# A change to a kernel

A Trainium2 kernel in raw Bass. Each change is traced through the code before it is run; then its result is given, and at the end why.

## The inputs

From the reference program:

~~~python
D_MODEL = 1024
BATCH = 1
SEQ = 512
DEPTH = 2
DEC_BATCH = 8
DEC_SEQ = 1
PAST_LEN = 256
PAGE_SIZE = 128
N_HEADS = 16
HEAD_DIM = D_MODEL // N_HEADS
N_KV = 4
HPG = N_HEADS // N_KV
N_BRANCH = 3
CMP_BLOCK = 32
CMP_HIDDEN = HEAD_DIM
SEL_BLOCK = 64
TOP_N = 16
WINDOW = 512
N_BUCKETS = 32
MAX_EXACT = N_BUCKETS // 2
MAX_DISTANCE = 1024
CONV_W = 3
D_FF = 256 * ((8 * D_MODEL // 3 + 255) // 256)
N_A = DEPTH // 2
N_B = DEPTH - N_A
Q_BLOCK = 32
EPS = 1e-6
kernel_name = 'yoco_shortconv_nsa_decoder_step'
_drawn_inputs = setup_inputs
def setup_inputs(seed: int = 0) -> dict:
    key = jax.random.key(seed)
    ks = iter(jax.random.split(key, 40))
    D = D_MODEL
    def nrm(shape, scale):
        return jax.random.normal(next(ks), shape, jnp.float32) * scale
    n_pages = PAST_LEN // PAGE_SIZE
    n_used = DEC_BATCH * n_pages
    n_pool = n_used + n_used // 4
    win_buf = min(WINDOW, PAST_LEN)
    return {
        'x_prompt': nrm((BATCH, SEQ, D), 1.0),
        'x_sample': nrm((DEC_BATCH, DEC_SEQ, D), 1.0),
        'c_prompt': nrm((BATCH, D), 1.0),
        'c_sample': nrm((DEC_BATCH, D), 1.0),
        'cache_kv': nrm((n_pool, PAGE_SIZE, 4, N_KV, HEAD_DIM), 1.0),
        'cache_win': nrm((DEC_BATCH, win_buf, 2, N_KV, HEAD_DIM), 1.0),
        'state_conv_a': nrm((N_A, DEC_BATCH, CONV_W - 1, D), 1.0),
        'state_ffn_conv': nrm((DEPTH, DEC_BATCH, CONV_W - 1, 2 * D_FF), 1.0),
        'page_table': jax.random.permutation(next(ks), n_pool)[:n_used].reshape(DEC_BATCH, n_pages).astype(jnp.int32),
        'mod_w': nrm((DEPTH, 2, D, 3 * D), 0.5 * D ** -0.5),
        'mod_b': nrm((DEPTH, 2, 3 * D), 0.01),
        'norm_g': 1.0 + nrm((DEPTH, 4, D), 0.05),
        'a_w_in': nrm((N_A, D, 3 * D), D ** -0.5),
        'a_conv_w': nrm((N_A, CONV_W, D), CONV_W ** -0.5),
        'a_conv_b': nrm((N_A, D), 0.01),
        'a_w_out': nrm((N_A, D, D), D ** -0.5),
        'kv_mod_w': nrm((D, 2 * D), 0.5 * D ** -0.5),
        'kv_mod_b': nrm((2 * D,), 0.01),
        'kv_norm_g': 1.0 + nrm((D,), 0.05),
        'w_kv': nrm((D, 6 * N_KV * HEAD_DIM), D ** -0.5),
        'cmp_pe': nrm((2, CMP_BLOCK, HEAD_DIM), 0.1),
        'cmp_w1': nrm((2, CMP_BLOCK * HEAD_DIM, CMP_HIDDEN), (CMP_BLOCK * HEAD_DIM) ** -0.5),
        'cmp_w2': nrm((2, CMP_HIDDEN, HEAD_DIM), CMP_HIDDEN ** -0.5),
        'b_w_qg': nrm((N_B, D, N_HEADS * HEAD_DIM + N_BRANCH * N_HEADS), D ** -0.5),
        'b_w_out': nrm((N_B, N_HEADS * HEAD_DIM, D), (N_HEADS * HEAD_DIM) ** -0.5),
        'rel_bias': nrm((N_BUCKETS, N_HEADS), 0.5),
        'ffn_w_up': nrm((DEPTH, D, 2 * D_FF), D ** -0.5),
        'ffn_conv_w': nrm((DEPTH, CONV_W, 2 * D_FF), CONV_W ** -0.5),
        'ffn_conv_b': nrm((DEPTH, 2 * D_FF), 0.01),
        'ffn_w_down': nrm((DEPTH, D_FF, D), D_FF ** -0.5),
    }
def setup_inputs(seed=0):
    import zlib
    import numpy as np
    out = dict(_drawn_inputs(seed))
    spreads = {}
    factors = {'a_conv_b': 8.0, 'kv_mod_b': 4.819, 'ffn_conv_b': 8.0}
    for name, (base, spread) in spreads.items():
        noise = np.random.default_rng([zlib.crc32(name.encode()), seed]).standard_normal(out[name].shape)
        drawn = base * np.exp(spread * noise) if base else spread * noise
        out[name] = jnp.asarray(drawn.astype(out[name].dtype))
    for name, factor in factors.items():
        out[name] = (out[name] * factor).astype(out[name].dtype)
    return out
~~~

## The kernel

This version passes the check below. Parts that the changes do not touch are left out, as marked.

~~~python
import math
from contextlib import ExitStack
import numpy as np
import concourse.bass as bass
from concourse import mybir
D = 1024
NP = 512
NS = 8
NT = NP + NS
HALF = NT // 2
KT = D // 128
FF = 2816
FT = FF // 128
FH = FT // 2
NC9 = NS + 1
# ... lines 16 to 20 left out
PSO = 512 - HALF
# ... lines 22 to 25 left out
R_C, R_XS = 2304, 2432
PT_TILES = 20
UNITS = [("mix_in", 24), ("mix_out", 8), ("up00", 22), ("down00", 8), ("up01", 22), ("down01", 8),
         ("kv", 12), ("q", 8), ("attn_out", 8), ("up10", 22), ("down10", 8), ("up11", 22), ("down11", 8)]
UBASE, _n = {}, 0
for _name, _c in UNITS:
    UBASE[_name] = _n
    _n += _c
KV_SLOTS = [0, 1, 3, 5, 2, 4]
MODS = ([(0, c, z) for c, z in enumerate(("z2", "z0", "z1", "z2", "z0", "z1"))]
# ... lines 36 to 58 left out
def constants():
    ident = np.eye(128, dtype=np.float32)
# ... lines 61 to 82 left out
def decoder_step(nc, A, O):
# ... lines 84 to 88 left out
    AX = mybir.AxisListType
    ctx = ExitStack()
    with ctx:
# ... lines 92 to 100 left out
        def keep(name, *shape, dt=f32):
            return place(name, shape, dt)[0]
        x = keep("x", 128, KT, NT)
        o, o_at = place("o", (128, KT, NT))
        h_hi, h_at = place("h_hi", (128, KT, NT), f32r)
        h_lo = keep("h_lo", 128, KT, NT, dt=f32r)
# ... lines 107 to 110 left out
        PT = keep("PT", 128, PT_TILES * 128)
        modT = keep("modT", 128, 4 * len(MODS), NC9)
        ident = keep("ident", 128, 128)
        ones = keep("ones", 128, 128)
# ... lines 115 to 118 left out
        tab = keep("tab", 33, 16)
        tabr = keep("tabr", 32, 128)
        tabp = keep("tabp", 33, 16)
        sca = keep("sca", 128, KT, NS)
        scf = keep("scf", 128, 2, 2 * FT, NS)
        up10 = keep("up10", 128, 10, 2 * FT)
# ... lines 125 to 130 stand in the diff
        sq = keep("sq", 128, NT)
        sqt = [keep(f"sqt{s}", 128, NT) for s in range(2)]
# ... lines 133 to 138 stand in the diff
        z_at = at[0]
        def layer(start):
            pos = [start]
            def put(name, *shape, dt=f32):
                t, off = place(name, shape, dt, pos[0])
                pos[0] += (int(np.prod(shape[1:])) * 4 + 31) // 32 * 32
# ... lines 145 to 155 left out
        mw = {}
        for where, start, count in (("z", z_at, 3), ("h", h_at, 2), ("w", w_at, 2)):
# ... lines 158 to 242 left out
        pu = [ctx.enter_context(nc.psum_tensor(f"pu{s}", [128, 1024], f32)) for s in range(2)]
        pn = ctx.enter_context(nc.psum_tensor("pn", [128, 1024], f32))
        pm = [ctx.enter_context(nc.psum_tensor(f"pm{s}", [128, 512], f32))[:, :] for s in range(2)]
        prod = [p[:, PSO:PSO + NT] for p in pu]
        pnb = [pn[:, 0:512], pn[:, 512:1024]]
        def mod_places(q):
            k, c, _ = MODS[q]
            if k == 2 and c >= 4:
                out, tr = pu[0][:, 512 * (q % 2):512 * (q % 2) + 512], pu[1][:, 512 * (q % 2):512 * (q % 2) + 512]
            elif k in (0, 1, 3) and c >= 4:
# ... lines 253 to 260 stand in the diff
        def sem(name):
            if name not in sems:
                sems[name] = ctx.enter_context(nc.semaphore(name))
            return sems[name]
        def PTv(row, n):
            return PT[:, row:row + n]
        def site(k):
            b0 = 24 * k
            return modT[:, b0:b0 + 8, :], modT[:, b0 + 8:b0 + 16, :], modT[:, b0 + 16:b0 + 24, :] if k < 4 else None
        def turns(e, count, body, first=False):
# ... lines 271 to 274 left out
        def hold(e, semaphore, value):
            e.wait_ge(semaphore, value)
            e.sem_inc(S["passed"], 1)
        class Chain:
# ... lines 279 to 285 left out
            def link(self, ins):
                self.mark(ins)
                self.settle()
# ... lines 289 to 300 left out
        names = """passed consts_in tables_in x_in tr_done tr_taken_a tr_taken_v ones_set tab_set prep_done
            lines_out mod_in_z0 mod_in_z1 mod_in_z2 mod_in_h0 mod_in_h1 mod_in_w0 mod_in_w1 mod_done mod_row mod_t mod_kept
            w_landed0 w_landed1 w_hi_ready w_lo_ready unit_done out_taken
            sq_ready sq_added norm_done rs_ready rstd_ready
# ... lines 305 to 311 stand in the diff
            H_in0 H_in1 H_in2 H_in3 head_used q_in_sb
# ... lines 313 to 317 left out
        S = {n: sem(n) for n in names}
# ... lines 319 to 339 left out
        def _(sp):
# ... lines 341 to 346 left out
            for row, src in ((R_MODB, A["mod_b"].rearrange("l s (t c) -> (l s t) c", c=128)),
# ... lines 348 to 360 left out
                while k < n:
                    t, p = divmod(row + k, 128)
                    full = (n - k) // 128 if p == 0 else 0
# ... lines 364 to 374 left out
            def mod_weights(q):
                k, c, where = MODS[q]
# ... lines 377 to 379 left out
                src = w_kvm if k == 4 else w_mod[k]
# ... lines 381 to 439 left out
            for c in range(2):
                def cached(i, first):
                    for s in range(4):
                        if not (first and c == 0):
                            hold(sp, S["page_tr"], 8 * c + 4 * i + s - 3)
                        for g in range(2):
                            v = sp.value_load(pti[0:1, bass.ds(8 * i + 2 * s + g, 1)], min_val=0, max_val=19)
                            src = A["cache_kv"][bass.ds(v, 1), :, c].rearrange("o p g d -> (o p) (g d)")
# ... lines 448 to 474 left out
            def bias_lines(T):
                gp, it = divmod(T, 2)
                for u in range(2):
                    for f in range(2):
# ... lines 479 to 481 left out
                        row = 8 * gp + 4 * f + 2 * it + u
                        src = bass.AP(lines_d.tensor, row * 1024 + 385, [[1, 128], [1, 512]])
# ... lines 484 to 498 left out
            for part, done, ld in (("k", "sk_tr", kld), ("v", "sv_done", vld)):
# ... lines 500 to 503 left out
                def cached_rows(i, first):
                    for s in range(4):
                        if not first:
                            hold(sp, S[done], 4 * i + s - 3)
                        for g in range(2):
                            v = sp.value_load(pti[0:1, bass.ds(8 * i + 2 * s + g, 1)], min_val=0, max_val=19)
                            src = A["cache_kv"][bass.ds(v, 1), :, 2 + kv].rearrange("o p g d -> (o p) (g d)")
                            sp.dma_start(ld[s][:, g, :], src).then_inc(S[f"s{part}_in{s}"], 16)
                        src = A["cache_win"][bass.ds(4 * i + s, 1), :, kv].rearrange("o (g p) h d -> (o p) g (h d)", p=128)
# ... lines 513 to 540 left out
        def _(pe):
            mm = nc.tensor.matmul
# ... lines 543 to 564 left out
            for c in range(2):
                t = group[0]
                pe.wait_ge(S["tr_taken_a" if t % 2 == 0 else "tr_taken_v"], (t - 4) // 2 + 1)
                mm(banks[t % 4][0:16, :], tab[:, :], line[:, 512 * c:512 * c + 512], start=True, stop=True)\
# ... lines 569 to 581 stand in the diff
                pe.wait_ge(S[f"mod_in_{where}"], 16 * (use + 1))
# ... lines 583 to 589 stand in the diff
                row, tr = mod_places(q)[1:]
                pe.wait_ge(S["mod_row"], q + 1)
# ... lines 592 to 621 stand in the diff
                pe.wait_ge(S["w_lo_ready"], n + 1)
                if slot is None:
                    slot = s
                    if not (isinstance(n, int) and n < 2):
                        pe.wait_ge(S["out_taken"], n - 1)
                else:
                    pe.wait_ge(S["out_taken"], n)
                kk = KOF[phase]
                for k in range(kk):
                    for name, value in waits:
                        pe.wait_ge(S[name], value + k)
# ... lines 633 to 639 left out
                last.then_inc(S["unit_done"], 1)
            def phase(name, hi, lo, waits=(), extra=None):
                def body(i, first):
                    for u in range(2):
                        unit(name, i, u, hi, lo, waits=waits if first and u == 0 else ())
                    if first and extra is not None:
                        extra()
                turns(pe, dict(UNITS)[name] // 2, body, first=True)
# ... lines 648 to 653 stand in the diff
                    mod_transpose(gates)
                    mod_transpose(gates + 1)
                for hh in range(2):
                    if hh == 0:
                        phase(f"up{l}0", h_hi, h_lo, waits=[("hlo_ready", 9 * q + 2)], extra=gate_transposes)
                    else:
                        phase(f"up{l}1", h_hi, h_lo)
                    phase(f"down{l}{hh}", act_hi, act_lo, waits=[("act_lo_done", FH * (2 * l + hh) + 1)])
# ... lines 662 to 689 left out
            tiles = [okv[:, m, :] for m in range(8)] + [kT[:, m, :] for m in range(4)]
# ... lines 691 to 947 left out
        def _(act):
            fn = nc.scalar.activation
            banks = [pnb[0], pnb[1], pm[0], pm[1]]
            def split_hi(phase, i, s, first=False):
                w_wait(act, phase, i, s)
                if not first:
                    act.wait_ge(S["unit_done"], UBASE[phase] + 2 * i + s - 1)
                k = KOF[phase]
                fn(w_hi[s][:, 0:k, :], w_raw[s][:, 0:k, :], ACT.Copy).then_inc(S["w_hi_ready"], 1)
            def rows(first, last):
                for q in range(first, last):
                    out, row, _ = mod_places(q)
                    act.wait_ge(S["mod_done"], q + 1)
# ... lines 961 to 985 stand in the diff
                act.wait_ge(S["tr_done"], t + 1)
# ... lines 987 to 993 left out
                else:
                    i, kk = divmod(t - 5, 2)
                    last = fn(x[:, 4 * kk:4 * kk + 4, 128 * i:128 * i + 128], bank.rearrange("p (k c) -> p k c", k=4), ACT.Copy)
                last.then_inc(S["tr_taken_a"], 1)
            act.wait_ge(S["tr_done"], 15)
            fn(lrow[:, 512:1024], banks[2][0:16, :], ACT.Copy).then_inc(S["tr_taken_a"], 1)
# ... lines 1000 to 1006 stand in the diff
            act.wait_ge(S["lines_out"], 16)
            split_hi("mix_in", 0, 0, first=True)
            split_hi("mix_in", 0, 1, first=True)
            sh, s_, _ = site(0)
            affine(0, s_, sh)
            def mix_in(i, first, last_turn=False):
                for u in range(6):
                    j, part = 2 * i + u // 3, u % 3
                    n = 6 * i + u
                    act.wait_ge(S["unit_done"], n + 1)
                    if not (first and u < 3):
                        act.wait_ge(S["z_made" if part < 2 else "mixed"], j)
                    fn((sg, yb[0], af)[part][:, :], prod[u % 2], ACT.Copy).then_inc(S["out_taken"], 1)
# ... lines 1020 to 1028 left out
            def split_next(i, u):
# ... lines 1030 to 1032 left out
                act.wait_ge(S["unit_done"], 2 * k + s - 1)
                fn(w_hi[s][:, 0:KT, :], w_raw[s][:, 0:KT, :], ACT.Copy).then_inc(S["w_hi_ready"], 1)
            act.wait_ge(S["hlo_ready"], 9)
# ... lines 1036 to 1040 left out
                act.dma_start(O["new_ffn_conv_sample"][l, :, 0, :], A["state_ffn_conv"][l, :, 1, :]).then_inc(S["win_out"], 16)
            act.dma_start(O["new_conv_a_sample"][0, :, 0, :], A["state_conv_a"][0, :, 1, :]).then_inc(S["win_out"], 16)
# ... lines 1043 to 1049 stand in the diff
                def body(i, first, last_turn=False):
# ... lines 1051 to 1060 stand in the diff
                            split_hi(name, i + 1, s)
                        elif m is None and name in NEXT:
# ... lines 1063 to 1072 stand in the diff
                        for s in range(2):
                            split_hi(NEXT[name], 0, s)
                body(0, True)
                with act.Fori(1, 3) as i:
                    body(i, False)
                body(3, False, last_turn=True)
            def up_phase(name, half):
                def body(i, first, last_turn=False):
                    for s in range(2):
                        n = UBASE[name] + 2 * i + s
                        act.wait_ge(S["unit_done"], n + 1)
# ... lines 1084 to 1103 left out
            def ffn(l, q):
                sh, s_, _ = site(2 * l + 1)
                affine(q, s_, sh, gates=MOD_AT[2 * l + 1] + 4)
                if l == 1:
                    act.wait_ge(S["ub_zero"], 2)
# ... lines 1109 to 1115 stand in the diff
                    act.wait_ge(S["s_out"], 16 * 5)
                fn(st[:, 0:4, :], pm[0][0:88, :].rearrange("p (a c) -> p a c", a=4), ACT.Copy)
                fn(st[:, 4, :], pm[1][0:88, 0:128], ACT.Copy).then_inc(S["s_taken"], 1)
                act.wait_ge(S["s_taken"], 2 + l)
                act.dma_start(O["new_ffn_conv_prompt"][l, 0].rearrange("j (t c) -> (j t) c", c=128), st[:, 0, :])\
                   .then_inc(S["s_out"], 16)
                for f in range(2):
# ... lines 1123 to 1147 stand in the diff
                for s in range(2):
                    m = 2 * c + s
                    act.wait_ge(S["unit_done"], UBASE["kv"] + m + 1)
                    dst = okv[:, m, :] if m < 8 else kT[:, m - 8, :]
                    if m == 8:
                        act.wait_ge(S["hlo_ready"], 27)
                    fn(dst, prod[s], ACT.Copy).then_inc(S["out_taken"], 1)
                    if c < 5:
                        split_hi("kv", c + 1, s)
            for n in range(15):
# ... lines 1158 to 1161 left out
                if n < 12:
                    dst, src = kvt[:, n % 4, 512 * (n // 4):512 * (n // 4) + 512], banks[t % 4]
                else:
                    dst, src = kvs[:, 512 * (n - 12):512 * (n - 12) + 512], banks[t % 4][0:NS, :]
# ... lines 1166 to 1220 left out
                fn(q_tile[:, :], prod[0], ACT.Copy, scale=0.125).then_inc(S["out_taken"], 1)
# ... lines 1222 to 1297 left out
            for n in range(8):
# ... lines 1299 to 1301 left out
                fn(h_hi[:, 4 * kk:4 * kk + 4, 128 * i:128 * i + 128], bank.rearrange("p (t c) -> p t c", t=4), ACT.Copy)\
                    .then_inc(S["oh_ready"], 1)
            act.wait_ge(S["oS_done"], 1)
# ... lines 1305 to 1315 stand in the diff
            for n in range(10):
                act.wait_ge(S["y_tr"], n + 1)
                if n < 8:
# ... lines 1319 to 1321 left out
                    fn(yt[i % 2][:, 512 * (n % 2):512 * (n % 2) + 512], banks[n % 4], ACT.Copy).then_inc(S["y_kept"], 1)
                else:
                    fn(yts[:, 512 * (n % 2):512 * (n % 2) + 512], banks[n % 4][0:NS, :], ACT.Copy).then_inc(S["y_kept"], 1)
            act.wait_ge(S["win_out"], 16 * 11)
            act.wait_ge(S["kvp_out"], 16 * 4)
            act.wait_ge(S["s_out"], 16 * 8)
        @block.vector
        def _(dve):
            v = nc.vector
            banks = [pnb[0], pnb[1], pm[0], pm[1]]
# ... lines 1332 to 1343 stand in the diff
                bank = banks[t % 4]
# ... lines 1345 to 1368 left out
            v.tensor_copy(st_z[0:1, 0:1], ones[0:1, 0:1]).then_inc(S["prep_done"], 1)
            def mods(first, last):
                for q in range(first, last):
                    dve.wait_ge(S["mod_t"], q + 1)
                    ft = 24 * MODS[q][0] + 4 * MODS[q][1]
                    v.tensor_tensor(modT[:, ft:ft + 4, :], mod_places(q)[2].rearrange("p (t r) -> p t r", t=4),
                                    wide(PT[:, ft:ft + 4], NC9), ALU.add).then_inc(S["mod_kept"], 1)
            def norm_scale(k, kept):
                s_ = site(k)[1]
                dve.wait_ge(S["mod_kept"], kept)
                ch.link(v.scalar_tensor_tensor(s_, s_, 1.0, wide(PTv(R_NG + 16 * k, 8) if k < 4 else PTv(R_KVG, 8), NC9),
                                               ALU.add, ALU.mult))
            def norm_gate(k, kept):
# ... lines 1382 to 1409 stand in the diff
                for k in range(KT):
# ... lines 1411 to 1416 stand in the diff
                ch.mark(v.tensor_tensor(y[:, NP:NT], y[:, NP:NT], history_term, ALU.add))
                ch.link(v.scalar_tensor_tensor(y[:, 0:NP], u[:, 1:1 + NP], w[1], y[:, 0:NP], ALU.mult, ALU.add))
                return v.scalar_tensor_tensor(y[:, 0:NP], u[:, 0:NP], w[0], y[:, 0:NP], ALU.mult, ALU.add)
# ... lines 1420 to 1440 left out
            def mix(i, first):
                for e in range(2):
# ... lines 1443 to 1455 left out
                    dve.wait_ge(S["out_taken"], 6 * i + 3 * e + 3)
                    if first and e == 0:
                        dve.wait_ge(S["hlo_ready"], 9)
                        mods(4, 6)
                    else:
                        dve.wait_ge(S["mix_lo"], j)
                    v.tensor_tensor(hf[0][:, :], yb[1][:, :], af[:, :], ALU.mult).then_inc(S["mixed"], 1)
                    split_lo(6 * i + 3 * e + 4, e % 2, KT)
# ... lines 1464 to 1474 stand in the diff
                def body(i, first, last=False):
                    j = FH * half + i
                    for s in range(2):
                        n = UBASE[f"up{l}{half_l}"] + 2 * i + s
                        dve.wait_ge(S["out_taken"], n + 1)
# ... lines 1480 to 1495 left out
                ch.turns(FH, 6, body, first=(half_l == 0), last=True)
# ... lines 1497 to 1505 stand in the diff
                    body(i, False)
                body(3, False, True)
            def ffn(l, q):
                sh, s_, _ = site(2 * l + 1)
                modulate(q, s_, sh)
                ffn_pairs(l, 2 * l, 0)
                out_splits(f"down{l}0")
                ffn_pairs(l, 2 * l + 1, 1)
# ... lines 1514 to 1524 stand in the diff
            dve.wait_ge(S["w_lo_ready"], UBASE["kv"] + 2)
# ... lines 1526 to 1528 left out
            for n in range(15):
# ... lines 1530 to 1533 left out
                if n < 12:
                    dst, src = kvt[:, n % 4, 512 * (n // 4):512 * (n // 4) + 512], banks[t % 4]
                else:
                    dst, src = kvs[:, 512 * (n - 12):512 * (n - 12) + 512], banks[t % 4][0:NS, :]
# ... lines 1538 to 1563 left out
            def bias(step):
# ... lines 1565 to 1598 left out
            def gather(step):
# ... lines 1600 to 1608 left out
                dst = Oacc[:, i, bass.ds(64 * (8 * gp + 4 * it + 2 * u + f), 64)]
# ... lines 1610 to 1612 left out
                else:
                    ins = v.scalar_tensor_tensor(dst, O_, c, dst, ALU.mult, ALU.add)
# ... lines 1615 to 1634 left out
            rows = sc[:, :, :, :].rearrange("p i e n -> p (i e) n")
# ... lines 1636 to 1658 left out
            for n in range(8):
                i, g = divmod(n, 2)
                dve.wait_ge(S["c_out"], n + 1)
                dst = Oacc[:, i, 512 * g:512 * g + 512]
# ... lines 1663 to 1693 left out
            for n in range(8):
# ... lines 1695 to 1697 left out
                v.tensor_tensor(h_lo[:, 4 * kk:4 * kk + 4, 128 * i:128 * i + 128], bank,
                                h_hi[:, 4 * kk:4 * kk + 4, 128 * i:128 * i + 128].bitcast(f32), ALU.subtract)\
# ... lines 1700 to 1702 left out
            v.tensor_tensor(h_lo[:, :, NP:NT], oS[:, :, :], h_hi[:, :, NP:NT].bitcast(f32), ALU.subtract)\
# ... lines 1704 to 1714 stand in the diff
            mean(7)
            update(3, site(3)[2])
        @block.gpsimd
        def _(pool):
# ... lines 1719 to 1724 left out
            def add_square(m, k, s, first):
                pool.wait_ge(S["sq_ready"], 8 * m + k + 1)
                if first:
                    if m > 0:
                        pool.wait_ge(S["norm_done"], m)
                    g.tensor_copy(sq[:, :], sqt[s][:, :]).then_inc(S["sq_added"], 1)
# ... lines 1731 to 1747 stand in the diff
            last.then_inc(S["ub_zero"], 1)
            def mix(i, first, last_turn=False):
# ... lines 1750 to 1763 left out
            mix(3, False, last_turn=True)
            def out_phase(name, m):
                if name == "attn_out":
                    split_lo(name, 0, 0)
# ... lines 1768 to 1774 stand in the diff
                body(0, True)
                with pool.Fori(1, 3) as i:
                    body(i, False)
                body(3, False, last_turn=True)
            def up_phase(name, half, half_l):
                def body(i, first, last_turn=False):
                    j = FH * half + i
                    for s in range(2):
                        pool.wait_ge(S["out_taken"], UBASE[name] + 2 * i + s + 1)
                        g.tensor_copy(up10[:, :, bass.ds(FH * half_l + i + FT * s, 1)].rearrange("p t o -> p (t o)"),
                                      ub[s][:, NP:NP + 10]).then_inc(S["up10_kept"], 1)
                    pool.wait_ge(S["act_hi_done"], j + 1)
                    g.tensor_tensor(act_lo[:, bass.ds(i, 1), :].rearrange("p o n -> p (o n)"), af[:, :],
                                    act_hi[:, bass.ds(i, 1), :].rearrange("p o n -> p (o n)").bitcast(f32), ALU.subtract)\
                        .then_inc(S["act_lo_done"], 1)
                body(0, True)
                with pool.Fori(1, FH - 1) as i:
# ... lines 1792 to 1808 stand in the diff
            for c in range(2):
                pool.wait_ge(S["out_taken"], UBASE["q"])
                pool.wait_ge(S["unit_done"], UBASE["q"])
                if c == 1:
# ... lines 1813 to 1819 stand in the diff
                for u in range(2):
                    split_lo("q", T + 1, u)
            pool.wait_ge(S["unit_done"], UBASE["attn_out"])
# ... lines 1823 to 1825 left out
            pool.wait_ge(S["q_set"], 1)
# ... lines 1827 to 1834 stand in the diff
            ffn(1, 4)
# ... lines 1836 to 1843 left out
def kernel(**inputs):
# ... lines 1845 to 1851 left out
    for name in _INS + list(tables):
        a = _np.ascontiguousarray(inputs[name] if name in inputs else tables[name])
        arrays[f"in_{name}"] = a
        ins[name] = nc.dram_tensor(f"in_{name}", a.shape, _mybir.dt.from_np(a.dtype), kind="ExternalInput").ap()
# ... lines 1856 to 1860 left out
~~~

## The check

Each version is built for the chip and then run in the instruction-level simulator with its race detector on. The run must end, and the outputs must be finite and agree with the reference within bounds. A version can fail by a data race, a semaphore race, a deadlock, NaN or inf, wrong values, a read of memory that it has not written, or a refusal by the build. The simulator fills memory that was never written with NaN and refuses most reads of bytes that still belong to an earlier tile.

## Change 1, to the kernel above

~~~diff
--- before.py
+++ after.py
@@ -125,6 +125,7 @@
         z10 = keep("z10", 128, 10, KT)
         zflag = keep("zflag", 128, 1)
         hemb = keep("hemb", 128, 1)
+        sel9 = keep("sel9", 128, NC9)
         pti = keep("pti", 1, 16, dt=i32)
         n_at = at[0]
         rstd = keep("rstd", 128, NT)
@@ -133,6 +134,7 @@
         nt = [keep(f"nt{s}", 128, NT) for s in range(2)]
         hf = [keep(f"hf{s}", 128, NT) for s in range(2)]
         n_end = at[0]
+        hfs = [hf[0], hf[1], sq]
         ts = keep("ts", 128, KT, NS)
         st = keep("st", 88, 5, 128)
         st_z = keep("st_z", 80, 128)
@@ -253,8 +255,8 @@
                 out, tr = pm[q % 2], pnb[q % 2]
             else:
                 out, tr = pu[q % 2][:, 0:512], pu[q % 2][:, 512:1024]
-            row = (nt if k in (0, 2) else hf if k == 4 or c < 4 else sqt)[q % 2][0:NC9, 0:512]
-            return out[0:NC9, :], row, tr[:, 0:4 * NC9]
+            row = (nt if k in (0, 2) else hf if k == 4 or c < 4 else sqt)[q % 2][:, 0:512]
+            return out, row, tr[:, 0:4 * NC9]
         lines_d = nc.dram_tensor("lines_d", [16, 1024], f32).ap()
         gates_d = nc.dram_tensor("gates_d", [8, 48], f32).ap()
         sems = {}
@@ -305,7 +307,7 @@
             t_ready hf_ready hhi_ready hlo_ready x_updated dve_seq
             z_made mixed mix_hi mix_lo z10_kept ub_zero
             conv_done silu_done af_ready act_hi_done act_lo_done up10_kept
-            half_added s_tr s_taken s_out
+            s_tr s_taken s_out
             pe_in cmpw_in pages_in0 pages_in1 pages_in2 pages_in3
             w1_zero page_tr page_rows rt_rest hid_done hid_act hid_lin hid_tanh cmp_done cmp_kept pe_tr line_in
             cb_done cb_kept gate_w_in wg_hi_s wg_lo_s g_done g_tr g_kept g_sent g_back g_rt
@@ -569,13 +571,23 @@
                     .then_inc(S["tr_done"], 1)
                 group[0] += 1
             def norm_sum(m):
-                pe.wait_ge(S["sq_added"], 8 * (m + 1))
-                if m == 0:
-                    pe.wait_ge(S["ones_set"], 1)
-                for hh in range(2):
-                    last = mm(pn[:, PSO + HALF * hh:PSO + HALF * (hh + 1)], ones[:, :], sq[:, HALF * hh:HALF * (hh + 1)],
-                              start=True, stop=True)
-                last.then_inc(S["norm_done"], 1)
+                for src, name, value in ((sq, "sq_added", 8 * m + 7), (sqt[1], "sq_ready", 8 * m + 8)):
+                    pe.wait_ge(S[name], value)
+                    for hh in range(2):
+                        last = mm(pn[:, PSO + HALF * hh:PSO + HALF * (hh + 1)], ones[:, :], src[:, HALF * hh:HALF * (hh + 1)],
+                                  start=(src is sq), stop=(src is not sq))
+                        if src is not sq:
+                            last.then_inc(S["norm_done" if hh else "sq_added"], 1)
+            def norm_tiles(m, tiles):
+                for k in tiles:
+                    pe.wait_ge(S["sq_ready"], 8 * m + k + 1)
+                    for hh in range(2):
+                        last = mm(pn[:, PSO + HALF * hh:PSO + HALF * (hh + 1)], ones[:, :], o[:, k, HALF * hh:HALF * (hh + 1)],
+                                  start=(k == 0), stop=(k == KT - 1))
+                        if hh == 0:
+                            last.then_inc(S["sq_added"], 1)
+                        elif k == KT - 1:
+                            last.then_inc(S["norm_done"], 1)
             def mod_product(q, tiles=range(KT)):
                 where = MODS[q][2]
                 use = sum(1 for m in MODS[:q] if m[2] == where)
@@ -583,7 +595,9 @@
                 if q >= 2:
                     pe.wait_ge(S["mod_row"], q - 1)
                 for k in tiles:
-                    last = mm(mod_places(q)[0], PT[:, R_C + k:R_C + 72:8], mw[where][:, k, :], start=(k == 0), stop=(k == KT - 1))
+                    j = k % 4
+                    last = mm(mod_places(q)[0][32 * j:32 * j + 32, :], PT[:, R_C + k:R_C + k + 249:8], mw[where][:, k, :],
+                              start=(k < 4), stop=(k >= 4))
                 if k == KT - 1:
                     last.then_inc(S["mod_done"], 1)
             def mod_transpose(q):
@@ -592,30 +606,31 @@
                 if q >= 2:
                     pe.wait_ge(S["mod_kept"], q - 1)
                 for t in range(4):
-                    last = nc.tensor.transpose(tr[:, NC9 * t:NC9 * t + NC9], row[:, 128 * t:128 * t + 128],
-                                               ident[0:NC9, 0:NC9])
+                    last = mm(tr[:, NC9 * t:NC9 * t + NC9], row[:, 128 * t:128 * t + 128], sel9[:, :], start=True, stop=True)
                 last.then_inc(S["mod_t"], 1)
             def mod_pair(q):
                 for step in (mod_product, mod_transpose):
                     step(q)
                     step(q + 1)
             def mod_boundary(q, m, extra=None):
-                mod_product(q, range(KT // 2))
+                mod_product(q)
                 norm_sum(m)
-                mod_product(q, range(KT // 2, KT))
+                mod_product(q + 1)
+                mod_transpose(q)
+                mod_product(q + 2)
+                mod_transpose(q + 1)
                 if extra is not None:
                     extra()
-                for r in range(q + 1, q + 3):
-                    mod_product(r)
-                    mod_transpose(r - 1)
-                norm_sum(m + 1)
+                mod_product(q + 3)
                 mod_transpose(q + 2)
-                mod_product(q + 3)
+                norm_tiles(m + 1, range(4))
                 mod_transpose(q + 3)
+                norm_tiles(m + 1, range(4, KT))
             pe.wait_ge(S["tr_taken_a"], 8)
             pe.wait_ge(S["tr_taken_v"], 7)
             mod_pair(0)
-            norm_sum(0)
+            pe.wait_ge(S["ones_set"], 1)
+            norm_tiles(0, range(KT))
             mod_pair(2)
             def unit(phase, i, s, hi, lo, slot=None, waits=()):
                 n = UBASE[phase] + 2 * i + s
@@ -648,6 +663,7 @@
             def ffn(l, q):
                 gates = MOD_AT[2 * l + 1] + 4
                 pe.wait_ge(S["rs_ready"], 4 * l + 3)
+                pe.wait_ge(S["s_taken"], 1 + l)
                 mod_product(gates)
                 mod_product(gates + 1)
                 def gate_transposes():
@@ -961,25 +977,27 @@
                     if q >= 2:
                         act.wait_ge(S["mod_t"], q - 1)
                     fn(row, out, ACT.Copy).then_inc(S["mod_row"], 1)
-            def squares(m, tiles, waits, between={}):
+            def squares(m, waits, between={}):
                 for k in range(KT):
                     for name, value in waits(k):
                         act.wait_ge(S[name], value)
-                    if 8 * m + k >= 2:
-                        act.wait_ge(S["sq_added"], 8 * m + k - 1)
-                    fn(sqt[k % 2][:, :], tiles[:, k, :], ACT.Square).then_inc(S["sq_ready"], 1)
+                    fn(o[:, k, :], x[:, k, :], ACT.Square).then_inc(S["sq_ready"], 1)
                     if k in between:
                         rows(between[k], between[k] + 1)
             def root(m):
                 act.wait_ge(S["rs_ready"], m + 1)
                 fn(rstd[:, :], rstd[:, :], ACT.Sqrt).then_inc(S["rstd_ready"], 1)
             def affine(q, scale, shift, gates=None):
-                for k in range(KT):
-                    act.wait_ge(S["t_ready"], 8 * q + k + 1)
-                    if 8 * q + k >= 2:
-                        act.wait_ge(S["hlo_ready"], 9 * ((8 * q + k - 2) // 8) + (8 * q + k - 2) % 8 + 2)
-                    fn(hf[k % 2][:, 0:NP], nt[k % 2][:, 0:NP], ACT.Identity, bias=shift[:, k, 0:1], scale=scale[:, k, 0:1])\
-                        .then_inc(S["hf_ready"], 1)
+                for k in range(KT + 1):
+                    if k < KT:
+                        act.wait_ge(S["t_ready"], 8 * q + k + 1)
+                        if 8 * q + k >= 3:
+                            act.wait_ge(S["hlo_ready"], 9 * ((8 * q + k - 3) // 8) + (8 * q + k - 3) % 8 + 2)
+                        fn(hfs[k % 3][:, 0:NP], nt[k % 2][:, 0:NP], ACT.Identity, bias=shift[:, k, 0:1], scale=scale[:, k, 0:1])\
+                            .then_inc(S["hf_ready"], 1)
+                    if k > 0:
+                        act.wait_ge(S["hf_ready"], 8 * q + k)
+                        fn(h_hi[:, k - 1, 0:NP], hfs[(k - 1) % 3][:, 0:NP], ACT.Copy).then_inc(S["hhi_ready"], 1)
                     if gates is not None and k in (4, 7):
                         rows(gates + k // 7, gates + k // 7 + 1)
             for t in range(0, 13, 2):
@@ -1000,7 +1018,7 @@
             act.wait_ge(S["tr_taken_a"], 8)
             act.wait_ge(S["tr_taken_v"], 7)
             act.dma_start(lines_d, lrow[:, :]).then_inc(S["lines_out"], 16)
-            squares(0, x, lambda k: [("prep_done", 1)] if k == 0 else [])
+            squares(0, lambda k: [("prep_done", 1)] if k == 0 else [])
             rows(0, 2)
             root(0)
             rows(2, 4)
@@ -1043,7 +1061,7 @@
             with act.Fori(1, 3) as i:
                 mix_in(i, False)
             mix_in(3, False, last_turn=True)
-            def out_phase(name, m, second=False, halves=0):
+            def out_phase(name, m, second=False):
                 if name == "attn_out":
                     split_hi(name, 0, 0)
                     split_hi(name, 0, 1)
@@ -1051,10 +1069,7 @@
                     for s in range(2):
                         n, k = UBASE[name] + 2 * i + s, 2 * i + s
                         act.wait_ge(S["unit_done"], n + 1)
-                        if second:
-                            act.wait_ge(S["half_added"], 8 * halves + k)
-                            fn(nt[0][:, :], prod[s], ACT.Copy).then_inc(S["out_taken"], 1)
-                        else:
+                        if not second:
                             act.sem_inc(S["passed"], 1)
                             fn(o[:, bass.ds(k, 1), :].rearrange("p a n -> p (a n)"), prod[s], ACT.Copy).then_inc(S["out_taken"], 1)
                         if not last_turn:
@@ -1063,10 +1078,7 @@
                             split_hi(NEXT[name], 0, s)
                         if m is not None:
                             act.wait_ge(S["sq_added"], 8 * m + k - 1)
-                            if second:
-                                hold(act, S["half_added"], 8 * halves + k + 1)
-                            else:
-                                hold(act, S["out_taken"], n + 1)
+                            hold(act, S["out_taken"], n + 1)
                             fn(sqt[s][:, :], o[:, bass.ds(k, 1), :].rearrange("p a n -> p (a n)"), ACT.Square)\
                                 .then_inc(S["sq_ready"], 1)
                     if last_turn and m is not None and name in NEXT:
@@ -1109,7 +1121,7 @@
                 up_phase(f"up{l}0", 2 * l)
                 out_phase(f"down{l}0", None)
                 up_phase(f"up{l}1", 2 * l + 1)
-                out_phase(f"down{l}1", 4 * l + 3, second=True, halves=l)
+                out_phase(f"down{l}1", 4 * l + 3, second=True)
             def history_out(l):
                 act.wait_ge(S["s_tr"], 2 + l)
                 if l == 1:
@@ -1123,25 +1135,25 @@
                     dst = O["new_ffn_conv_sample"][l, :, 1, :].rearrange("(a f) (t c) -> f t a c", f=2, c=128)
                     act.dma_start(dst[f], st[44 * f:44 * f + 44, 1:5, :]).then_inc(S["s_out"], 16)
             out_phase("mix_out", 1)
+            rows(6, 8)
+            root(1)
+            rows(8, 9)
+            squares(2, lambda k: [("x_updated", k + 2)], between={1: 9})
             act.wait_ge(S["s_tr"], 1)
             fn(st_z[:, :], pm[0][0:80, 0:128], ACT.Copy).then_inc(S["s_taken"], 1)
+            root(2)
             act.wait_ge(S["s_taken"], 1)
             act.dma_start(O["new_conv_a_prompt"][0, 0].rearrange("j (t c) -> (j t) c", c=128), st_z[0:16, :])\
                .then_inc(S["s_out"], 16)
             act.dma_start(O["new_conv_a_sample"][0, :, 1, :].rearrange("b (t c) -> b t c", c=128), st_z[16:80, :])\
                .then_inc(S["s_out"], 16)
-            root(1)
-            rows(6, 7)
-            squares(2, x, lambda k: [("x_updated", k + 2)], between={1: 7, 6: 8})
-            root(2)
-            rows(9, 10)
             ffn(0, 1)
+            rows(12, 14)
             root(3)
-            rows(12, 13)
+            rows(14, 15)
+            squares(4, lambda k: [("x_updated", 9 + k + 2)], between={1: 15})
+            root(4)
             history_out(0)
-            squares(4, x, lambda k: [("x_updated", 9 + k + 2)], between={1: 13, 6: 14})
-            root(4)
-            rows(15, 16)
             sh, s_, _ = site(4)
             affine(2, s_, sh)
             for c in range(6):
@@ -1305,11 +1317,11 @@
             fn(h_hi[:, :, NP:NT], oS[:, :, :], ACT.Copy).then_inc(S["oh_ready"], 1)
             act.wait_ge(S["olo_ready"], 9)
             out_phase("attn_out", 5)
+            rows(22, 24)
             root(5)
-            rows(22, 23)
-            squares(6, x, lambda k: [("x_updated", 18 + k + 2)], between={1: 23, 6: 24})
+            rows(24, 25)
+            squares(6, lambda k: [("x_updated", 18 + k + 2)], between={1: 25})
             root(6)
-            rows(25, 26)
             ffn(1, 4)
             root(7)
             history_out(1)
@@ -1332,12 +1344,15 @@
             ch = Chain(dve, S["dve_seq"])
             def wide(ap, n):
                 return ap.unsqueeze(2).to_broadcast([ap.shape[0], ap.shape[1], n])
+            v.memset(PT[:, R_C + 72:R_XS], 0.0)
+            v.memset(PT[:, R_XS + 64:PT_TILES * 128], 0.0)
             v.memset(ones[:, :], 1.0).then_inc(S["ones_set"], 1)
             v.memset(tab[32:33, :], 1.0).then_inc(S["tab_set"], 1)
             dve.wait_ge(S["consts_in"], 16 * 8)
             dve.wait_ge(S["tab_set"], 1)
             v.tensor_copy(tabp[:, :].rearrange("t (g q f) -> t g q f", g=2, q=4),
                           tab[:, :].rearrange("t (g f q) -> t g q f", g=2, f=2))
+            v.tensor_reduce(sel9[:, :], ident[:, :].rearrange("p (j r) -> p r j", j=4)[:, 0:NC9, :], AX.X, ALU.add)
             v.tensor_copy(tabr[:, :].rearrange("t (h b) -> t h b", b=NS), wide(tab[0:32, :], NS))
             for t in range(1, 15, 2):
                 dve.wait_ge(S["tr_done"], t + 1)
@@ -1382,28 +1397,31 @@
                 gate = site(k)[2]
                 dve.wait_ge(S["mod_kept"], kept)
                 ch.link(v.tensor_tensor(gate, gate, wide(PTv(R_NG + 16 * k + 8, 8), NC9), ALU.mult))
-            def mean(m):
+            def mean(m, during=None):
                 dve.wait_ge(S["norm_done"], m + 1)
                 ch.link(v.tensor_scalar(rstd[:, :], pn[:, PSO:PSO + NT], 1.0 / D, EPS, ALU.mult, ALU.add))
                 v.reciprocal(rstd[:, :], rstd[:, :]).then_inc(S["rs_ready"], 1)
+                if during is not None:
+                    mods(during, during + 1)
                 dve.wait_ge(S["rstd_ready"], m + 1)
             rs_s = rstd[:, NP:NT].unsqueeze(1).to_broadcast([128, KT, NS])
             def modulate(q, scale, shift):
-                if q > 0:
-                    dve.wait_ge(S["hlo_ready"], 9 * q)
                 ch.link(v.tensor_tensor(ts[:, :, :], x[:, :, NP:NT], rs_s, ALU.mult))
                 ch.link(v.tensor_tensor(ts[:, :, :], ts[:, :, :], scale[:, :, 1:NC9], ALU.mult))
                 ch.link(v.tensor_tensor(ts[:, :, :], ts[:, :, :], shift[:, :, 1:NC9], ALU.add))
-                v.tensor_copy(h_hi[:, :, NP:NT], ts[:, :, :]).then_inc(S["hhi_ready"], 1)
+                ch.link(v.tensor_copy(h_hi[:, :, NP:NT], ts[:, :, :]))
+                v.tensor_tensor(h_lo[:, :, NP:NT], ts[:, :, :], h_hi[:, :, NP:NT].bitcast(f32), ALU.subtract)\
+                    .then_inc(S["hlo_ready"], 1)
                 for k in range(KT + 1):
                     if k < KT:
                         if 8 * q + k >= 2:
                             dve.wait_ge(S["hf_ready"], 8 * q + k - 1)
                         v.tensor_tensor(nt[k % 2][:, 0:NP], x[:, k, 0:NP], rstd[:, 0:NP], ALU.mult).then_inc(S["t_ready"], 1)
                     if k > 0:
-                        dve.wait_ge(S["hf_ready"], 8 * q + k)
-                        v.tensor_copy(h_hi[:, k - 1, 0:NP], hf[(k - 1) % 2][:, 0:NP]).then_inc(S["hhi_ready"], 1)
-            def update(p, gate):
+                        dve.wait_ge(S["hhi_ready"], 8 * q + k)
+                        v.tensor_tensor(h_lo[:, k - 1, 0:NP], hfs[(k - 1) % 3][:, 0:NP], h_hi[:, k - 1, 0:NP].bitcast(f32),
+                                        ALU.subtract).then_inc(S["hlo_ready"], 1)
+            def update(p, gate, kept={}):
                 ch.link(v.tensor_tensor(ts[:, :, :], o[:, :, NP:NT], rs_s, ALU.mult))
                 ch.link(v.tensor_tensor(ts[:, :, :], ts[:, :, :], gate[:, :, 1:NC9], ALU.mult))
                 v.tensor_tensor(x[:, :, NP:NT], x[:, :, NP:NT], ts[:, :, :], ALU.add).then_inc(S["x_updated"], 1)
@@ -1411,6 +1429,8 @@
                     ch.link(v.tensor_tensor(nt[k % 2][:, 0:NP], o[:, k, 0:NP], rstd[:, 0:NP], ALU.mult))
                     v.scalar_tensor_tensor(x[:, k, 0:NP], nt[k % 2][:, 0:NP], gate[:, k, 0:1], x[:, k, 0:NP], ALU.mult, ALU.add)\
                      .then_inc(S["x_updated"], 1)
+                    if k in kept:
+                        mods(kept[k], kept[k] + 1)
                 dve.wait_ge(S["x_updated"], 9 * (p + 1))
             def conv(y, u, w, b, history_term):
                 ch.link(v.tensor_scalar(y[:, :], u[:, 2:2 + NT], w[2], b, ALU.mult, ALU.add))
@@ -1464,11 +1484,9 @@
             ch.turns(4, 10, mix, first=True)
             out_splits("mix_out")
             norm_gate(0, 6)
-            mean(1)
-            update(0, site(0)[2])
-            mods(6, 9)
+            mean(1, during=6)
+            update(0, site(0)[2], kept={1: 7, 3: 8, 6: 9})
             mean(2)
-            mods(9, 10)
             norm_scale(1, 10)
             def ffn_pairs(l, half, half_l):
                 gates = MOD_AT[2 * l + 1] + 4
@@ -1497,9 +1515,9 @@
             def add_halves(l):
                 def body(i, first, last=False):
                     for s in range(2):
-                        dve.wait_ge(S["out_taken"], UBASE[f"down{l}1"] + 2 * i + s + 1)
+                        dve.wait_ge(S["unit_done"], UBASE[f"down{l}1"] + 2 * i + s + 1)
                         ok = o[:, bass.ds(2 * i + s, 1), :].rearrange("p a n -> p (a n)")
-                        v.tensor_tensor(ok, ok, nt[0][:, :], ALU.add).then_inc(S["half_added"], 1)
+                        v.tensor_tensor(ok, ok, prod[s], ALU.add).then_inc(S["out_taken"], 1)
                         if not last:
                             split_lo(UBASE[f"down{l}1"] + 2 * i + 2 + s, s, FH)
                 with dve.Fori(0, 3) as i:
@@ -1514,11 +1532,9 @@
                 add_halves(l)
             ffn(0, 1)
             norm_gate(1, 12)
-            mean(3)
-            update(1, site(1)[2])
-            mods(12, 15)
+            mean(3, during=12)
+            update(1, site(1)[2], kept={1: 13, 3: 14, 6: 15})
             mean(4)
-            mods(15, 16)
             norm_scale(4, 16)
             sh, s_, _ = site(4)
             modulate(2, s_, sh)
@@ -1704,11 +1720,9 @@
                 .then_inc(S["olo_ready"], 1)
             out_splits("attn_out")
             norm_gate(2, 22)
-            mean(5)
-            update(2, site(2)[2])
-            mods(22, 25)
+            mean(5, during=22)
+            update(2, site(2)[2], kept={1: 23, 3: 24, 6: 25})
             mean(6)
-            mods(25, 26)
             norm_scale(3, 26)
             ffn(1, 4)
             norm_gate(3, 28)
@@ -1731,17 +1745,6 @@
                 else:
                     pool.wait_ge(S["sq_added"], 8 * m + k)
                     g.tensor_tensor(sq[:, :], sq[:, :], sqt[s][:, :], ALU.add).then_inc(S["sq_added"], 1)
-            def trail(q):
-                for k in range(KT + 1):
-                    pool.wait_ge(S["hhi_ready"], 9 * q + k + 1)
-                    if k == 0:
-                        dst, full, hi = h_lo[:, :, NP:NT], ts[:, :, :], h_hi[:, :, NP:NT]
-                    else:
-                        dst, full, hi = h_lo[:, k - 1, 0:NP], hf[(k - 1) % 2][:, 0:NP], h_hi[:, k - 1, 0:NP]
-                    g.tensor_tensor(dst, full, hi.bitcast(f32), ALU.subtract).then_inc(S["hlo_ready"], 1)
-            for k in range(KT):
-                add_square(0, k, k % 2, k == 0)
-            trail(0)
             pool.wait_ge(S["mod_done"], 4)
             for s in range(2):
                 last = g.memset(ub[s][:, 0:2], 0.0)
@@ -1768,7 +1771,8 @@
                     split_lo(name, 0, 1)
                 def body(i, first, last_turn=False):
                     for s in range(2):
-                        add_square(m, 2 * i + s, s, first and s == 0)
+                        if not (last_turn and s == 1):
+                            add_square(m, 2 * i + s, s, first and s == 0)
                     if last_turn and name in NEXT:
                         for s in range(2):
                             split_lo(NEXT[name], 0, s)
@@ -1792,17 +1796,11 @@
                     body(i, False)
                 body(FH - 1, False, last_turn=True)
             def ffn(l, q):
-                trail(q)
                 up_phase(f"up{l}0", 2 * l, 0)
                 up_phase(f"up{l}1", 2 * l + 1, 1)
                 out_phase(f"down{l}1", 4 * l + 3)
             out_phase("mix_out", 1)
-            for k in range(KT):
-                add_square(2, k, k % 2, k == 0)
             ffn(0, 1)
-            for k in range(KT):
-                add_square(4, k, k % 2, k == 0)
-            trail(2)
             pool.wait_ge(S["unit_done"], UBASE["kv"] + 1)
             g.memset(w1b[:, :, :], 0.0)
             g.memset(w2b[:, :, :], 0.0).then_inc(S["w1_zero"], 1)
@@ -1813,7 +1811,6 @@
                     pool.wait_ge(S["hid_done"], 1)
                 for gp in range(2):
                     g.tensor_copy(RT[:, gp, 0:NP], okv[:, 2 * c + gp, 0:NP]).then_inc(S["rt_rest"], 1)
-            trail(3)
             split_lo("q", 0, 0)
             split_lo("q", 0, 1)
             for T in range(3):
@@ -1827,8 +1824,6 @@
             pool.wait_ge(S["c_out"], 8)
             g.memset(pTm[:, :, :], 0.0).then_inc(S["p_zero"], 1)
             out_phase("attn_out", 5)
-            for k in range(KT):
-                add_square(6, k, k % 2, k == 0)
             for s in range(2):
                 last = g.memset(ub[s][:, 0:2], 0.0)
             last.then_inc(S["ub_zero"], 1)
~~~

### Trace

1. The diff in order:
 - `sel9` [128,9] is added, and `hfs` names hf0, hf1 and `sq`.
 - `mod_places` returns all 128 partitions.
 - Semaphore `half_added` goes.
 - `norm_sum` reads `sq` plus `sqt[1]`. A new `norm_tiles` reads `o`.
 - `mod_product` writes four 32-row groups, and `mod_transpose` multiplies by `sel9`.
 - `mod_boundary` is reordered. PE gains an `s_taken` wait.
 - ACT `squares` writes `o`, and `affine` also writes `h_hi`.
 - DVE zeroes PT tails, takes over `h_lo`, and adds the second FFN half straight from PSUM.
 - Pool loses `trail` and the even `add_square` runs.

2. `PT[:, R_C + k:R_C + k + 249:8]` gives 32 columns. For k=7 the last is 2304+7+248=2559, inside 20*128=2560. Columns 2304–2375 are the nine conditioning rows, 2376–2431 and 2496–2559 are memset, and 2432–2495 hold the sample rows. Do the sample rows leak in? They become output rows 16–23 of each group. `sel9[p,r]` sums ident over p=32j+r for r<9, so those rows get weight 0 and are finite. Who writes PT's tail besides the memset? The ACT copy for t=4 stands in lines left out, so overlap cannot be excluded there. The printed bounds 72 and 64 match the used rows of the two tiles.

3. Accumulation: k=0..3 start in groups 0..3, and k=4..7 add to the same groups. The Trainium skill (PSUM) states that a start clears bits over bank × written quadrants, so four starts in one bank at different quadrants do not disturb each other. Each group holds k=j and k=j+4, and the `sel9` matmul adds the four groups. All 128 rows of `row` are written by the copy from `out` before PE reads them. `sel9` and the memsets precede DVE's `tr_taken_v` increments, and PE waits for 7.

4. `norm_sum(1)`: Pool increments `sq_added` for k=0..6 (9..15), and PE waits 15 and `sq_ready` 16. Then PE adds `sq` (start) and `sqt[1]`, incrementing `sq_added` to 16 and `norm_done` to 2. `norm_tiles(0)` increments `sq_added` 1..8 and `norm_done` to 1, and Pool's first turn waits `norm_done` 1. Can two engines' increments of `sq_added` be confused? Pool begins m only after PE's even sum ended, and PE begins its last increment only after Pool's seventh. For m=3, ACT's k=1 wait is 24, met by PE's tiles of m=2. The counts agree.

5. Deadlock at the first boundary, q=6:
 - PE product 6, `norm_sum(1)`, product 7 (`mod_row`≥6). ACT `rows(6,8)` needs `mod_done` 7 and 8 and `mod_t` 5 and 6.
 - Transpose 6 follows, then product 8 (`mod_row`≥7) and transpose 7 (`mod_kept`≥6). DVE mean(1) keeps 6, and ACT root(1) is reached without DVE's later mods.
 - `rows(8,9)` needs `mod_t`≥7, met. DVE keeps 7 after k=1 and 8 after k=3.
 - Product 9 needs `mod_row` 8. Transpose 8 needs `mod_row` 9 and `mod_kept` 7.
 - `norm_tiles(2, 0..3)` needs squares 0..3, which need updates 0..3. ACT row 9 after square 1 needs `mod_done` 10, already issued.
 - Transpose 9 lets DVE keep 9 after k=6, and tiles 4..7 finish.
 No cycle appears. ACT's `s_tr` wait needs only a transpose that PE issues before this boundary.

6. `pn` during the split sum: `norm_tiles` starts at k=0 and is interrupted by transpose q+3, whose `tr` is `pu` for these q. The halves 252–511 and 512–771 lie in separate banks. DVE's read of `pn` in the previous mean precedes `x_updated`, which precedes the first square.

7. `squares(2)` overwrites `o[:, k, :]` while DVE updates. ACT waits `x_updated` k+2: samples plus tiles 0..k, so both reads of tile k are done. For m=4 and m=6 the bases 9 and 18 hold. Later writers of `o` on ACT follow a PE unit that follows `norm_tiles`. At m=0 `o` may share bytes with staging, but `prep_done` follows the transposes.

8. `affine`/`modulate` by hand, q=0: DVE t1; ACT hf1; DVE t2; ACT hf2 and hhi1; DVE hlo2 (hlo1 was the samples). ACT k=3 waits hlo≥2, tile 0 having left hfs[0]. Middle, k=5: hlo≥4, tile 2 of hfs[2]. Last: k=8 only splits tile 7, DVE ends at 9. For q=1, k=0 the wait is 7 (tile 5) while tile 6 was the last that q=0's `affine` put in hfs[0]. Is that short? `t_ready` 9 is a DVE increment issued after all of q=0's subtractions, which closes it. `hhi_ready` now counts 8 per use, and the printed DVE wait uses 8q+k.

9. `sq` as third buffer: `norm_sum(1)` reads it before `norm_done` 2, and affine(1) follows root(2). Pool's m=3 write waits `sq_ready` 25, which follows PE units that waited for all `hlo_ready` of q=1. For q=3 any attention tile laid over `sq` would matter, and those placements are left out. The `hlo_ready` 27 wait before m==8 still covers the earlier use.

10. `add_halves`: DVE waits `unit_done`, adds `prod[s]` (one PSUM input) into `o`, and increments `out_taken`. Could it overtake ACT's last up increment? The down unit waits for `act_lo` of every tile, which follows that `out_taken`. ACT squares after `hold(out_taken, n+1)`. `nt[0]` drops out with `half_added`.

11. Gates go to `pm`, where the history transposes sit. PE waits `s_taken` 1 (st_z) for l=0 and 2 for l=1, and history_out(0) gives 2 before affine(2), so the kv transposes into `pm` are behind it as well.

12. Pool's second `ub` memset formerly followed `add_square(6)`, and now follows `out_phase("attn_out", 5)`. By its last `sq_ready` wait (47) attn_out's seventh unit has been taken, so the attention reads are past. ACT still waits `ub_zero` 2.

13. Weighing: no certain fault follows from the printed lines. The riskiest new access is ACT and PE using `o` as square storage, closed by `x_updated` k+2. Residual risk lies in hidden placements (`sq` at q=3, PT's tail copy). The forecast is a pass.

Verdict before the run: it passes the check (chance of passing: 72 in 100).

### Result

The version passed the check. It also gave the right result on a Trainium2 chip.

## Why change 1 passed

A near version failed with a data race:

~~~text
PsumBankConflict: PSUM bank conflict (core 0): PE WRITE(pm0) and the earlier Activation READ(pm0) both use PSUM bank 6, partitions 0-31, and nothing orders them: the earlier instruction is Activation instruction #156 and engine PE is only synchronized with Activation instructions through #155.
Prior Instruction I-8861 : ACT Activation wait:S[s_tr]>=1 out=[dt.float32@st_z_88_set:[[128, 80], [1, 128]]] in=[dt.float32@pm0_set:[[512, 80], [1, 128]], 0, 1, 0] func=ActivationFunctionType.Copy  update:S[s_taken]++1
[cut]
~~~

From that version to this one:

~~~diff
--- before.py
+++ after.py
@@ -664,4 +664,5 @@
                 gates = MOD_AT[2 * l + 1] + 4
                 pe.wait_ge(S["rs_ready"], 4 * l + 3)
+                pe.wait_ge(S["s_taken"], 1 + l)
                 mod_product(gates)
                 mod_product(gates + 1)
~~~

The tightest place is bank `pm[0]` at the first FFN. ACT's copy `fn(st_z[:, :], pm[0][0:80, 0:128], ACT.Copy)` formerly stood before `root(1)` and the squares of m=2. PE's old gate, `rs_ready` at 3, therefore implied that the copy was over. The change moves the copy behind `squares(2, ...)`. `rs_ready` 3 comes from DVE's `mean(2)`, which needs only PE's `norm_tiles(2, ...)` over those squares, so it no longer covers the copy.

PE's gate product then writes `pm[q % 2]`, starting with rows 0–31. `pe.wait_ge(S["s_taken"], 1 + l)` orders it: the copy itself increments `s_taken` to 1.

The near version lacks only that line. Its message names the pair: PE's write of `pm0` against Activation #156, the `st_z` copy waiting on `s_tr`. PE was synchronized through #155, likely the eighth square of m=2.

The rule is that two engines' accesses to one PSUM bank and quadrant must be ordered. The message shows the checker applying it, and the Trainium skill's PSUM page says such a collision is a hardware error. No chip run of the near version is shown. For l=1, `s_taken` 2 comes from the copies in `history_out(0)`.

The trace in hindsight. The forecast was right. Step 11 decided it, naming `pm` and the `s_taken` values 1 and 2. It did not say that `rs_ready` 3 stopped covering the copy, and step 1 leaves the moved copy out. Step 13 put the chief risk in `o`, closed by `x_updated` k+2; that closure recounts correctly, but the near version broke at `pm`.

The counts in steps 4, 5, 8 and 12 recount as written. Steps 2, 6, 7, 9, 11 and 12 lean partly on left-out lines: the PT copy, the later `MODS`, buffer placements, the transposes into `pm` and the attention reads. The pass settles the doubts over PT's tail and `sq` at q=3 for the simulator; the correct chip result is separate evidence.

To carry over. When a reader of a PSUM bank is moved later on its engine, check whether the semaphore that guards the bank's next writer still implies that read, or only work issued before it.
